# A change to a kernel

A Trainium2 kernel in Tile. Each change is traced through the code before it is run; then its result is given, and at the end why.

## The reference

~~~python
import jax, jax.numpy as jnp
from jax import lax
import numpy as np
D_MODEL = 2048
BATCH = 1
SEQ = 256
DEPTH = 1
FOX_HEADS = 8
FOX_HD = 128
FOX_WIDTH = FOX_HEADS * FOX_HD
Q_BLOCK = 128
MLSTM_HEADS = 4
MLSTM_DQK = 128
MLSTM_DV = 256
MLSTM_QK_WIDTH = MLSTM_HEADS * MLSTM_DQK
MLSTM_V_WIDTH = MLSTM_HEADS * MLSTM_DV
MLSTM_CHUNK = 64
D_FF = 5632
CONV_W = 3
EPS = 1e-6
OFF_FQ = 0
OFF_FK = OFF_FQ + FOX_WIDTH
OFF_FV = OFF_FK + FOX_WIDTH
OFF_FF = OFF_FV + FOX_WIDTH
OFF_MQ = OFF_FF + FOX_HEADS
OFF_MK = OFF_MQ + MLSTM_QK_WIDTH
OFF_MV = OFF_MK + MLSTM_QK_WIDTH
OFF_MO = OFF_MV + MLSTM_V_WIDTH
OFF_MI = OFF_MO + MLSTM_V_WIDTH
OFF_MF = OFF_MI + MLSTM_HEADS
OFF_GA = OFF_MF + MLSTM_HEADS
OFF_GM = OFF_GA + D_MODEL
D_IN = OFF_GM + D_MODEL
kernel_name = "hybrid_fox_mlstm_convffn"
def rmsnorm(x, g):
    x32 = x.astype(jnp.float32)
    y = x32 * lax.rsqrt(jnp.mean(x32 * x32, axis=-1, keepdims=True) + EPS)
    return (y * g.astype(jnp.float32)).astype(x.dtype)
def forgetting_attention(q, k, v, log_f):
    B, S, H, D = q.shape
    F = jnp.cumsum(log_f, axis=1).transpose(0, 2, 1)
    scale = D ** -0.5
    outs = []
    for blk in range(S // Q_BLOCK):
        q0, q1 = blk * Q_BLOCK, (blk + 1) * Q_BLOCK
        qb = q[:, q0:q1].astype(jnp.float32)
        kb = k[:, :q1].astype(jnp.float32)
        vb = v[:, :q1]
        logits = jnp.einsum('bqhd,bkhd->bhqk', qb, kb) * scale
        logits = logits + F[:, :, q0:q1, None] - F[:, :, None, :q1]
        q_pos = q0 + jnp.arange(Q_BLOCK)
        k_pos = jnp.arange(q1)
        causal = k_pos[None, :] <= q_pos[:, None]
        logits = jnp.where(causal, logits, -jnp.inf)
        p = jax.nn.softmax(logits, axis=-1)
        outs.append(jnp.einsum('bhqk,bkhd->bqhd', p.astype(vb.dtype), vb))
    return jnp.concatenate(outs, axis=1)
def mlstm_chunkwise(q, k, v, i_pre, log_f):
    B, S, H, DK = q.shape
    DV = v.shape[-1]
    L = MLSTM_CHUNK
    NC = S // L
    f32 = jnp.float32
    def chunks(a):
        return a.astype(f32).reshape(B, NC, L, H, a.shape[-1]).transpose(1, 0, 3, 2, 4)
    def gchunks(a):
        return a.astype(f32).reshape(B, NC, L, H).transpose(1, 0, 3, 2)
    qc = chunks(q) * (DK ** -0.5)
    kc, vc = chunks(k), chunks(v)
    ic, fc = gchunks(i_pre), gchunks(log_f)
    causal = jnp.tril(jnp.ones((L, L), dtype=bool))
    def step(carry, inp):
        C, n, m = carry
        qt, kt, vt, it, ft = inp
        b = jnp.cumsum(ft, axis=-1)
        dlog = b[..., :, None] - b[..., None, :] + it[..., None, :]
        dlog = jnp.where(causal, dlog, -jnp.inf)
        inter = b + m[..., None]
        m_row = jnp.maximum(inter, dlog.max(axis=-1))
        s = jnp.einsum('bhtd,bhsd->bhts', qt, kt) * jnp.exp(dlog - m_row[..., None])
        inter_w = jnp.exp(inter - m_row)
        num = inter_w[..., None] * jnp.einsum('bhtd,bhde->bhte', qt, C) + jnp.einsum('bhts,bhse->bhte', s, vt)
        den = inter_w * jnp.einsum('bhtd,bhd->bht', qt, n) + s.sum(axis=-1)
        h = num / jnp.maximum(jnp.abs(den), jnp.exp(-m_row))[..., None]
        bL = b[..., -1]
        w_log = bL[..., None] - b + it
        m_new = jnp.maximum(bL + m, w_log.max(axis=-1))
        decay = jnp.exp(bL + m - m_new)
        ws = jnp.exp(w_log - m_new[..., None])
        C_new = decay[..., None, None] * C + jnp.einsum('bhs,bhsd,bhse->bhde', ws, kt, vt)
        n_new = decay[..., None] * n + jnp.einsum('bhs,bhsd->bhd', ws, kt)
        return (C_new, n_new, m_new), h
    init = (jnp.zeros((B, H, DK, DV), f32), jnp.zeros((B, H, DK), f32), jnp.zeros((B, H), f32))
    _, hs = lax.scan(step, init, (qc, kc, vc, ic, fc))
    return hs.transpose(1, 0, 3, 2, 4).reshape(B, S, H, DV).astype(v.dtype)
def causal_dwconv(u, w, b):
    S = u.shape[1]
    up = jnp.pad(u, ((0, 0), (CONV_W - 1, 0), (0, 0)))
    out = b
    for j in range(CONV_W):
        out = out + up[:, j:j + S] * w[j]
    return out
def setup_inputs(seed: int = 0) -> dict:
    key = jax.random.key(seed)
    ks = jax.random.split(key, 20)
    nrm = lambda k, shape, s: jax.random.normal(k, shape, jnp.float32) * s
    L = DEPTH
    return {
        "x": nrm(ks[0], (BATCH, SEQ, D_MODEL), 1.0),
        "norm1_g": 1.0 + nrm(ks[1], (L, D_MODEL), 0.1),
        "w_in": nrm(ks[2], (L, D_MODEL, D_IN), D_MODEL ** -0.5),
        "fox_f_bias": jnp.linspace(1.0, 4.0, FOX_HEADS, dtype=jnp.float32)[None] + nrm(ks[3], (L, FOX_HEADS), 0.1),
        "q_norm_g": 1.0 + nrm(ks[4], (L, FOX_HD), 0.1),
        "k_norm_g": 1.0 + nrm(ks[5], (L, FOX_HD), 0.1),
        "m_i_bias": nrm(ks[6], (L, MLSTM_HEADS), 0.1),
        "m_f_bias": jnp.linspace(3.0, 6.0, MLSTM_HEADS, dtype=jnp.float32)[None] + nrm(ks[7], (L, MLSTM_HEADS), 0.1),
        "m_norm_g": 1.0 + nrm(ks[8], (L, MLSTM_HEADS, MLSTM_DV), 0.1),
        "w_proj_a": nrm(ks[9], (L, FOX_WIDTH, D_MODEL), FOX_WIDTH ** -0.5),
        "w_proj_m": nrm(ks[10], (L, MLSTM_V_WIDTH, D_MODEL), MLSTM_V_WIDTH ** -0.5),
        "w_out": nrm(ks[11], (L, D_MODEL, D_MODEL), D_MODEL ** -0.5),
        "norm2_g": 1.0 + nrm(ks[12], (L, D_MODEL), 0.1),
        "w_up": nrm(ks[13], (L, D_MODEL, 2 * D_FF), D_MODEL ** -0.5),
        "conv_w": nrm(ks[14], (L, CONV_W, 2 * D_FF), CONV_W ** -0.5),
        "conv_b": nrm(ks[15], (L, 2 * D_FF), 0.02),
        "w_down": nrm(ks[16], (L, D_FF, D_MODEL), D_FF ** -0.5),
    }
def reference(x, norm1_g, w_in, fox_f_bias, q_norm_g, k_norm_g, m_i_bias, m_f_bias,
              m_norm_g, w_proj_a, w_proj_m, w_out, norm2_g, w_up, conv_w, conv_b, w_down):
    B, S, _ = x.shape
    for l in range(DEPTH):
        h = rmsnorm(x, norm1_g[l])
        z = jnp.einsum('bsd,de->bse', h, w_in[l])
        fq = rmsnorm(z[..., OFF_FQ:OFF_FK].reshape(B, S, FOX_HEADS, FOX_HD), q_norm_g[l])
        fk = rmsnorm(z[..., OFF_FK:OFF_FV].reshape(B, S, FOX_HEADS, FOX_HD), k_norm_g[l])
        fv = z[..., OFF_FV:OFF_FF].reshape(B, S, FOX_HEADS, FOX_HD)
        f_logf = jax.nn.log_sigmoid((z[..., OFF_FF:OFF_MQ] + fox_f_bias[l]).astype(jnp.float32))
        a_out = forgetting_attention(fq, fk, fv, f_logf).reshape(B, S, FOX_WIDTH)
        mq = z[..., OFF_MQ:OFF_MK].reshape(B, S, MLSTM_HEADS, MLSTM_DQK)
        mk = z[..., OFF_MK:OFF_MV].reshape(B, S, MLSTM_HEADS, MLSTM_DQK)
        mv = z[..., OFF_MV:OFF_MO].reshape(B, S, MLSTM_HEADS, MLSTM_DV)
        m_o = jax.nn.sigmoid(z[..., OFF_MO:OFF_MI]).reshape(B, S, MLSTM_HEADS, MLSTM_DV)
        m_ipre = (z[..., OFF_MI:OFF_MF] + m_i_bias[l]).astype(jnp.float32)
        m_logf = jax.nn.log_sigmoid((z[..., OFF_MF:OFF_GA] + m_f_bias[l]).astype(jnp.float32))
        hm = mlstm_chunkwise(mq, mk, mv, m_ipre, m_logf)
        m_out = (rmsnorm(hm, m_norm_g[l]) * m_o).reshape(B, S, MLSTM_V_WIDTH)
        g_a = jax.nn.sigmoid(z[..., OFF_GA:OFF_GM])
        g_m = jax.nn.sigmoid(z[..., OFF_GM:D_IN])
        merged = (g_a * jnp.einsum('bse,ed->bsd', a_out, w_proj_a[l])
                  + g_m * jnp.einsum('bse,ed->bsd', m_out, w_proj_m[l]))
        x = x + jnp.einsum('bsd,de->bse', merged, w_out[l])
        h2 = rmsnorm(x, norm2_g[l])
        u = causal_dwconv(jnp.einsum('bsd,df->bsf', h2, w_up[l]), conv_w[l], conv_b[l])
        u_gate, u_val = u[..., :D_FF], u[..., D_FF:]
        x = x + jnp.einsum('bsf,fd->bsd', jax.nn.silu(u_gate) * u_val, w_down[l])
    return x
_drawn_inputs = setup_inputs
def setup_inputs(seed=0):
    import zlib
    import numpy as np
    out = dict(_drawn_inputs(seed))
    spreads = {}
    factors = {'q_norm_g': 3.284, 'k_norm_g': 2.945, 'm_i_bias': 200.0, 'conv_b': 4.05}
    for name, (base, spread) in spreads.items():
        noise = np.random.default_rng([zlib.crc32(name.encode()), seed]).standard_normal(out[name].shape)
        drawn = base * np.exp(spread * noise) if base else spread * noise
        out[name] = __import__('jax').numpy.asarray(drawn.astype(out[name].dtype))
    for name, factor in factors.items():
        out[name] = (out[name] * factor).astype(out[name].dtype)
    return out
~~~

## The kernel

This version passes the check below. Parts that the changes do not touch are left out, as marked.

~~~python
from contextlib import ExitStack
import numpy as np
import concourse.bass as bass
import concourse.tile as tile
from concourse import mybir
from concourse._compat import with_exitstack
from concourse.masks import make_causal_mask, make_identity, make_upper_triangular
F32 = mybir.dt.float32
F32R = mybir.dt.float32r
BF16 = mybir.dt.bfloat16
AF = mybir.ActivationFunctionType
ALU = mybir.AluOpType
AX = mybir.AxisListType
P = 128
D = 2048
S = 256
KD = D // P
FH, FD = 8, 128
MH, MDK, MDV = 4, 128, 256
FOXW = FH * FD
MW = MH * MDV
DFF = 5632
NF = DFF // P
EPS = 1e-6
BIG = 1e30
NG = 16
MOG = (348, 346, 346)
PLAIN = "p" * 8
G_PAIRS = "pSpSpSpp"
WO_PAIRS = "pSpSpSpp"
Y_PAIRS = "p" + "SZpSZSp" * 2 + "SZpSZpp"
N_S = len(Y_PAIRS) - Y_PAIRS.count("p")
C_G1, C_G2, C_QG, C_KG, C_MG, C_CONV = 0, 16, 32, 33, 34, 42
CST = C_CONV + 2 * NF * 4
class Lazy:
    def __init__(self, f):
        self.f = f
    def __getitem__(self, i):
        return self.f(i)
@with_exitstack
def trunk(ctx: ExitStack, tc: tile.TileContext, a):
    nc = tc.nc
    const = ctx.enter_context(tc.tile_pool(name="const", bufs=1))
    wpool = ctx.enter_context(tc.tile_pool(name="wpool", bufs=3))
    big = ctx.enter_context(tc.tile_pool(name="big", bufs=1))
    work = ctx.enter_context(tc.tile_pool(name="work", bufs=2))
    dram = ctx.enter_context(tc.tile_pool(name="dram", bufs=1, space=bass.MemoryType.DRAM))
    psacc = ctx.enter_context(tc.tile_pool(name="psacc", bufs=4, space=bass.MemoryType.PSUM))
    psaux = ctx.enter_context(tc.tile_pool(name="psaux", bufs=4, space=bass.MemoryType.PSUM))
    def acc_tile(name):
        return psacc.tile([P, 512], F32, tag="acc", name=name)
    def aux_tile(name):
        return psaux.tile([P, 512], F32, tag="aux", name=name)
    def a8(name, shape, dtype=F32):
        return big.tile([P, *shape], dtype, tag="a8", bufs=14, name=name)
    def scratch(name, shape, tag="w2k", bufs=4):
        return work.tile(shape, F32, tag=tag, bufs=bufs, name=name)
    def junk_tile(n):
        return work.tile([P, 512], BF16, tag="junk", bufs=1, name="junk")[:, :n]
    def small(name, shape, bufs=4):
        return work.tile(shape, F32, tag=f"s_{name}", bufs=bufs, name=name)
    chunks, subs_of = [], []
    def add_chunk(ap, n, pieces=None):
        at = 0
        for kind in pieces or (n // 2, n):
            own = isinstance(kind, str)
            subs_of.append((len(chunks), kind if own else "part", None if own else slice(at, kind)))
            at = at if own else kind
        chunks.append((ap, n, ap.tensor.name))
    def add_b(ap, n):
        for i in range(ap.shape[0]):
            add_chunk(ap[i], 4 * n)
# ... lines 73 to 75 left out
    z_sums = []
    def add_pairs(ap, patterns):
        for i, kind in enumerate("".join(patterns)):
            if kind == "Z":
                t = dram.tile([P, 2048], F32, name=f"t{len(z_sums)}")
                z_sums.append((t, ap[i]))
                add_chunk(ap[i][:, 512:], 1536, (1024, 1536))
                add_chunk(t, 2048)
            else:
                add_chunk(ap[i], 2048, ("b", "b21", "t13", "t24") if kind == "S" else None)
    def sums_in_dram(i):
        t, w = z_sums[i]
        q = lambda x, n: x[:, n * 512 : (n + 1) * 512]
        b12, b11, b22, b21 = (q(w, n) for n in range(4))
        put_to = lambda o, x: lambda: nc.gpsimd.dma_start(o, x)
        add_to = lambda o, x: lambda: nc.gpsimd.dma_start(o, x, accum_op=ALU.add)
        return [
            put_to(
                t[:, :1024].rearrange("p (i c) -> p i c", i=2),
                b12.unsqueeze(1).to_broadcast([P, 2, 512]),
            ),
            add_to(t[:, :1024], w[:, 512:1536]),
            put_to(q(t, 2), q(t, 0)), add_to(q(t, 2), b22),
            put_to(q(t, 3), q(t, 2)), add_to(q(t, 3), b21),
        ]
    for name in ("w_fox", "w_mqk", "w_mv"):
        add_b(a[name], 512)
    add_pairs(a["w_g"], [PLAIN] + [G_PAIRS] * 3)
    add_b(a["w_p"], 512)
    add_pairs(a["w_out"], [WO_PAIRS] * 2)
    n = len(subs_of)
    add_b(a["w_up"], 512)
    subs_of[n + 1], subs_of[n + 2] = subs_of[n + 2], subs_of[n + 1]
    add_pairs(a["w_dn"], [Y_PAIRS] * 2)
    raws, subs, s_tiles, last_of = {}, {}, {"of": None}, {}
    n_chunk = len(chunks)
    def load_chunk(i, part=None):
        if i >= n_chunk or (i in raws and part != 1):
            return
        src, n, _ = chunks[i]
        if i not in raws:
            raws[i] = wpool.tile([P, 2048], F32, tag="raw", bufs=3, name=f"raw{i}")
        c = slice(0, n) if part is None else slice(part * n // 2, (part + 1) * n // 2)
        nc.sync.dma_start(raws[i][:, c], src[:, c])
    def split_sub(j):
        if j >= len(subs_of) or j in subs:
            return
        i, kind, cols = subs_of[j]
        load_chunk(i)
        if j < KD:
            put(hT[j][:, 0, :], hT[j][:, 1, :], xT[j], cst[:, C_G1 + j : C_G1 + j + 1])
        n = 512 if kind == "b21" else cols.stop - cols.start if cols else chunks[i][1] // 2
        raw, sums = raws[i], s_tiles.get("sums")
        if kind == "part":
            src = raw[:, cols]
        elif kind == "b":
            src = raw[:, 512:1536]
            if s_tiles["of"] != chunks[i][2]:
                s_tiles["of"] = chunks[i][2]
                s_tiles["sums"] = a8(f"sums{i}", [2048])
            sums = s_tiles["sums"]
            with tc.issue_after(last_of["wl"].ins):
                nc.vector.tensor_tensor(
                    sums[:, :1024].rearrange("p (i c) -> p i c", i=2),
                    raw[:, :512].unsqueeze(1).to_broadcast([P, 2, 512]),
                    src.rearrange("p (i c) -> p i c", i=2), ALU.add,
                )
        elif kind == "b21":
            src = raw[:, 1536:]
            nc.vector.tensor_tensor(sums[:, 1024:1536], raw[:, 1024:1536], sums[:, :512], ALU.add)
        elif kind == "t13":
            src = sums[:, :1024]
            nc.vector.tensor_tensor(sums[:, 1536:], raw[:, 1536:], sums[:, 1024:1536], ALU.add)
        else:
            src = sums[:, 1024:]
        wh = wpool.tile([P, 1024], F32R, tag="wh", bufs=4, name=f"wh{j}")
        wl = wpool.tile([P, 1024], F32R, tag="wl", bufs=4, name=f"wl{j}")
        nc.scalar.activation(wh[:, :n], src, AF.Copy)
        last_of["wl"] = nc.vector.tensor_tensor(
            wl[:, :n], src, wh[:, :n].bitcast(F32), ALU.subtract
        )
        subs[j] = (wh[:, :n], wl[:, :n])
    state = {"sub": 0}
    def next_sub(ahead=2):
        j = state["sub"]
        state["sub"] = j + 1
        i = subs_of[j][0]
        for c in range(i, i + 3):
            load_chunk(c)
        for q in range(j, j + ahead):
            split_sub(q)
        return subs.pop(j)
    tasks = []
    def run_tasks(n):
        for _ in range(min(n, len(tasks))):
            tasks.pop(0)()
    def put(hi, lo, src, scale=None):
        if scale is None:
            nc.scalar.activation(hi, src, AF.Copy)
            return nc.vector.tensor_tensor(lo, src, hi.bitcast(F32), ALU.subtract)
        else:
            nc.scalar.activation(hi, src, AF.Copy, scale=scale)
            nc.vector.scalar_tensor_tensor(
                out=lo, in0=src, scalar=scale, in1=hi.bitcast(F32), op0=ALU.mult, op1=ALU.subtract
            )
    def operand(name, n=KD):
        ts = [a8(f"{name}{i}", [4, 2, S], F32R) for i in range((n + 3) // 4)]
        return [ts[k // 4][:, k % 4] for k in range(n)], [
            ts[m // 2][:, 2 * (m % 2) : 2 * (m % 2) + 2] for m in range(n // 2)
        ]
    def put_pair(pair, src):
        return put(pair[:, :, 0, :], pair[:, :, 1, :], src.rearrange("p (k s) -> p k s", k=2))
    def put_sums(src, dst, keep):
        a11, a21, a12, a22 = (src[:, i * P : (i + 1) * P] for i in range(4))
        n = 4 if keep else 3
        sv = scratch("sv", [P, n * P])
        s2, s3, s4 = (sv[:, i * P : (i + 1) * P] for i in range(3))
        s1 = sv[:, 3 * P :] if keep else a21
        nc.vector.tensor_tensor(s3, a11, a21, ALU.subtract)
        nc.vector.tensor_tensor(s1, a21, a22, ALU.subtract)
        nc.vector.tensor_tensor(s2, s1, a11, ALU.subtract)
        nc.vector.tensor_tensor(s4, a12, s2, ALU.add)
        put(dst[0], dst[1], sv)
    def mm(out, lhsT, rhs, start, stop):
        last_of["mm"] = nc.tensor.matmul(out, lhsT, rhs, start=start, stop=stop)
    def product_b(outs, act, k, wh, wl, first, last):
        for tok in range(2):
            t = slice(tok * P, (tok + 1) * P)
            for o, w in zip(outs[tok], wh):
                mm(o, act[k][:, 1, t], w, first, False)
            for o, w in zip(outs[tok], wh):
                mm(o, act[k][:, 0, t], w, False, False)
            for o, w in zip(outs[tok], wl):
                mm(o, act[k][:, 0, t], w, False, last)
    def block_b(name, act, n_k, n, k0=0, per_chunk=1, pool=acc_tile):
        outs = [[pool(f"{name}_{tok}")[:, :n]] for tok in range(2)]
        for k in range(0, n_k, 2):
            wh, wl = next_sub()
            for q in range(2):
                ws = slice(q * n, (q + 1) * n)
                product_b(
                    outs, act, k0 + k + q, [wh[:, ws]], [wl[:, ws]],
                    k + q == 0, k + q == n_k - 1,
                )
            if k % 4 == 2:
                run_tasks(per_chunk)
        return [o[0] for o in outs]
    def products_a(z, act, ks, wh, wl, first, last):
        for q in range(0, len(ks), 2):
            two = [(slice(i * P, (i + 1) * P), act[ks[i]]) for i in (q, q + 1)]
            for i, (ws, x) in enumerate(two):
                mm(z, wh[:, ws], x.rearrange("p l s -> p (l s)"), first and q + i == 0, False)
            for i, (ws, x) in enumerate(two):
                mm(z[:, :S], wl[:, ws], x[:, 0, :], False, last and q + i == len(ks) - 1)
    def half_a(z, act, s, tasks_per_sub=1):
        wh, wl = next_sub()
        products_a(z, act, range(8 * s, 8 * s + 8), wh, wl, s == 0, s == 1)
        run_tasks(tasks_per_sub)
    def block_a(name, act, pool=acc_tile):
        z = pool(name)
        for s in range(2):
            half_a(z, act, s)
        return z
    def s_block(name, pairs, s_ops, pattern, pools, dst, add=True, per_piece=0):
        q = [[pools[0](f"{name}q{tok}{h}") for h in range(2)] for tok in range(2)]
        ps, late, left = {}, [], len(pattern) - pattern.count("p")
        n_s = left
        def prod(out, x, w, c, first, last):
            wh, wl = w[0][:, c * 512 : (c + 1) * 512], w[1][:, c * 512 : (c + 1) * 512]
            mm(out, x[1], wh, first, False)
            mm(out, x[0], wh, False, False)
            mm(out, x[0], wl, False, last)
        def piece():
            w = next_sub(4)
            for _ in range(min(2, len(late))):
                late.pop(0)()
            run_tasks(per_piece)
            return w
        def tt(o, x, y, op=ALU.add):
            late.append(lambda: nc.vector.tensor_tensor(o, x, y, op))
        for m, kind in enumerate(pattern):
            def op(i, tok):
                t = slice(tok * P, (tok + 1) * P)
                return pairs[m][:, i, 0, t], pairs[m][:, i, 1, t]
            if kind == "p":
                last = m == len(pattern) - 1
                ws = [piece(), piece()] if last else []
                todo = (
                    [(i, tok, h) for h in range(2) for tok in range(2) for i in range(2)] if last
                    else [(i, tok, h) for i in range(2) for h in range(2) for tok in range(2)]
                )
                for i, tok, h in todo:
                    if i == len(ws):
                        ws.append(piece())
                    prod(q[tok][h], op(i, tok), ws[i], 1 - h, m == 0 and i == 0, last and i == 1)
                continue
            first, last = left == n_s, left == 1
            left -= 1
            s1, s2, s3, s4 = s_ops[m]
            w = piece()
            if first:
                ps = {i: pools[1](f"{name}p{i}") for i in (1, 5, 7, 6)}
            prod(ps[1], op(0, 0), w, 0, first, last)
            prod(q[0][1], s4, w, 1, False, False)
            prod(q[0][0], op(1, 0), piece(), 0, False, False)
            w = piece()
            prod(ps[5], s1, w, 0, first, last)
            prod(ps[7], s3, w, 1, first, last)
            w = piece()
            prod(ps[6], s2, w, 0, first, last)
            prod(q[1][0], op(1, 1), w, 1, False, False)
            if not last:
                continue
            c11, c12, c21, c22 = (dst(tok, h) for tok in range(2) for h in range(2))
            u2 = scratch("u2", [P, 512])
            if add:
                u3 = scratch("u3", [P, 512])
                late.append(lambda: nc.scalar.activation(u2, ps[1], AF.Copy))
                tt(c11, c11, ps[1])
                tt(u2, u2, ps[6])
# ... lines 296 to 300 left out
                tt(c22, c22, u3)
            else:
                late.append(lambda: nc.scalar.activation(c11, ps[1], AF.Copy))
                tt(u2, c11, ps[6])
                tt(c21, u2, ps[7])
                tt(c12, ps[5], u2, ALU.subtract)
                tt(c22, ps[5], c21, ALU.subtract)
        for f in late:
            f()
        return q
    def halves_added(z):
        t = scratch("sum", [P, S], tag="u1k", bufs=5)
        nc.scalar.activation(t, z[:, S:], AF.Copy)
        nc.vector.tensor_tensor(t, t, z[:, :S], ALU.add)
        return t
    cst = const.tile([P, CST], F32, name="cst")
    rows = const.tile([P, NG], F32, name="rows")
    nc.scalar.dma_start(cst[:, :C_CONV], a["cst"][:, :C_CONV])
    xts = [a8(f"xT{i}", [8, S]) for i in range(2)]
    xT = [xts[k // 8][:, k % 8] for k in range(KD)]
    hT, hT_pairs = operand("hT")
    def load_first(i):
        nc.sync.dma_start(
            xts[i // 4][:, 2 * (i % 4) : 2 * (i % 4) + 2, :], a["xT"][:, 2 * i : 2 * i + 2, :]
        )
        load_chunk(i, 0)
        load_chunk(i, 1)
# ... lines 328 to 332 left out
    for _ in range(9):
        nc.tensor.matmul(ps_warm, warm[:, :P], warm, start=True, stop=True)
    first = small("first", [P, 1], 1)
    nc.vector.memset(first, 0.0)
    nc.scalar.activation(first, first, AF.Square)
    ident = const.tile([P, P], F32, name="ident")
    identb = const.tile([P, P], BF16, name="identb")
    upper = const.tile([P, P], F32, name="upper")
    ones = const.tile([P, P], F32, name="ones")
    mhalf = const.tile([P, 8], F32, name="mhalf")
    seen = const.tile([P, 1], F32, name="seen")
    mask_qk = const.tile([P, P], BF16, name="mask_qk")
    mask_st = const.tile([P, P], BF16, name="mask_st")
    sel = const.tile([3 * 32, FH, P], BF16, name="sel")
    nFT = const.tile([3 * 32, S], BF16, name="nFT")
    MT = const.tile([3 * 32, S], BF16, name="MT")
    def when_there(x):
        return nc.gpsimd.tensor_copy(seen, x[:, :1].bitcast(F32))
    def make_constants():
# ... lines 352 to 369 left out
    def bf16_parts(parts, rest):
        for i, p in enumerate(parts):
            nc.vector.tensor_copy(p, rest)
            if i < 2:
                nc.vector.tensor_tensor(rest, rest, p, ALU.subtract)
    def rsqrt_mean(out, ss, n, tmp):
        nc.vector.tensor_scalar(tmp, ss, 1.0 / n, EPS, ALU.mult, ALU.add)
        nc.gpsimd.tensor_tensor(out, tmp, mhalf[:, : out.shape[1]], ALU.pow)
    rb = const.tile([P, S], F32, name="rb")
    r1, r2 = const.tile([P, 2], F32, name="r1"), const.tile([P, 2], F32, name="r2")
    def add_squares(ss, x):
        nc.scalar.activation(junk_tile(512), x, AF.Square, accum_out=ss)
    def norm(r, ss, n):
        t, v = small("ss", [P, 2], 1), small("v", [P, 2], 1)
        nc.vector.tensor_reduce(t, ss, AX.X, ALU.add)
        rsqrt_mean(r, t, n, v)
    def as_rows(r):
        dg = scratch("dg", [P, S], tag="u1k", bufs=5)
        for tok in range(2):
            nc.vector.tensor_scalar_mul(dg[:, tok * P : (tok + 1) * P], ident, r[:, tok : tok + 1])
        ps = aux_tile("ps_rb")
        mm(ps[:, :S], ones, dg, True, True)
        nc.scalar.activation(rb, ps[:, :S], AF.Copy)
    og = a8("og", [2, MW])
    g16 = const.tile([P, 2, NG], F32, name="g16")
    def gate_evac(z, n, at, c0):
        for tok in range(2):
            r = r1[:, tok : tok + 1]
            if c0:
                nc.vector.scalar_tensor_tensor(
                    out=g16[:, tok, :], in0=z[tok][:, :NG], scalar=r, in1=rows, op0=ALU.mult,
                    op1=ALU.add,
                )
            nc.scalar.activation(og[:, tok, at : at + n - c0], z[tok][:, c0:n], AF.Sigmoid, scale=r)
    xt = [a8(f"xt{tok}", [D]) for tok in range(2)]
    ss1 = const.tile([P, 2, 4], F32, name="ss1")
    z = [[acc_tile(f"mog{c}_{tok}")[:, :n] for c, n in enumerate(MOG[:2])] for tok in range(2)]
    for k in range(KD):
        wh, wl = next_sub()
# ... lines 409 to 427 left out
    at4 = const.tile([P, 2, MH], F32, name="at4")
    em = const.tile([P, 2, MH], F32, name="em")
    logf = const.tile([P, 2, 12], F32, name="logf")
    Fs = const.tile([P, 2, 12], F32, name="Fs")
# ... lines 432 to 450 left out
    def gates_b():
# ... lines 452 to 457 left out
        partb = work.tile([P, 3, 2, FH], BF16, tag="partb", bufs=1, name="partb")
# ... lines 459 to 465 left out
        for tok in range(2):
# ... lines 467 to 472 left out
    def gates_c():
        ps = aux_tile("ps_M")
        for tok in range(2):
            mm(ps[:, tok * MH : (tok + 1) * MH], rowM[:, tok * P : (tok + 1) * P],
               ident[:MH, :MH], True, True)
        bf16_parts([MT[32 * i : 32 * i + MH, :] for i in range(3)], rowM)
        m = small("m", [P, 2, MH], 1)
        nc.vector.tensor_tensor(
            m, Fs[:, :, FH:12], ps[:, : 2 * MH].rearrange("p (t h) -> p t h", h=MH), ALU.add
        )
        nc.scalar.activation(em, m, AF.Exp, scale=-1.0)
# ... lines 484 to 487 left out
    mv = big.tile([P, 2, MH, MDV + 2], F32, tag="mv", name="mv")
    nc.gpsimd.memset(mv[:, :, :, MDV:], 1.0)
    def transpose4(src, name):
        ps = aux_tile(name)
        for i in range(4):
            nc.tensor.transpose(ps[:, i * P : (i + 1) * P], src[:, i * P : (i + 1) * P], ident)
        return ps.rearrange("p (i s) -> p i s", i=4)
    def qk_evac(z, dst, b, gcol, scale, name):
        for tok in range(2):
            r = r1[:, tok : tok + 1]
# ... lines 498 to 511 left out
            def finish(tok=tok, qn=qn):
                ps = transpose4(qn, f"ps_{name}{b}{tok}")
                g = cst[:, gcol : gcol + 1]
                out = dst[:, 4 * b : 4 * b + 4, tok * P : (tok + 1) * P]
                nc.vector.tensor_scalar(out, ps, g, scale, ALU.mult, ALU.mult)
# ... lines 517 to 524 left out
    def whole(pair):
        v = scratch("gv", [P, 2, S])
        nc.vector.tensor_tensor(
            v, pair[:, :, 0, :].bitcast(F32), pair[:, :, 1, :].bitcast(F32), ALU.add
        )
        return v
    def normalised(m):
        v = whole(hT_pairs[m])
        nc.vector.tensor_tensor(v, v, rb.unsqueeze(1).to_broadcast([P, 2, S]), ALU.mult)
        put_pair(hN_pairs[m], v.rearrange("p k s -> p (k s)"))
    def gate_sums(m):
        i = g_sums.index(m)
        if i % 2 == 0:
            g_ops["tile"] = a8(f"gs{i}", [2, 2, 512], F32R)
        t, v = g_ops["tile"][:, i % 2], whole(hN_pairs[m])
        put_sums(v.rearrange("p k s -> p (k s)"), (t[:, 0], t[:, 1]), True)
        g_ops[m] = [
            (t[:, 0, c * P : (c + 1) * P], t[:, 1, c * P : (c + 1) * P]) for c in (3, 0, 1, 2)
        ]
    tasks.extend([lambda m=m: normalised(m) for m in range(KD // 2)])
    for b in range(2):
        z = block_b(f"fv{b}", hT, KD, 512)
        for tok in range(2):
# ... lines 548 to 552 left out
    def fox0(h):
        ps = aux_tile(f"ps_s{h}")
        for q0, n, o in ((0, P, 0), (P, S, P)):
            out = ps[:, o : o + n]
            mm(out, qT[:, h, q0 : q0 + P], kT[:, h, :n], True, False)
            mm(out, sel[:, h, :], nFT[:, :n], False, False)
            mm(ps[:, o + q0 : o + q0 + P], identb, mask_qk, False, True)
        live["s", h] = ps
# ... lines 561 to 573 left out
    def fox2(h):
        p = live.pop(("p", h))
        ps = aux_tile(f"ps_t{h}")
        for i in range(3):
            nc.tensor.transpose(ps[:, i * P : (i + 1) * P], p[:, i * P : (i + 1) * P], ident)
        pT = scratch("pT", [P, 512])
        nc.vector.tensor_copy(pT[:, P : 2 * P], ps[:, P : 2 * P])
        nc.vector.tensor_copy(pT[:, 0:P], ps[:, 0:P])
        nc.vector.tensor_copy(pT[:, 2 * P : 3 * P], ps[:, 2 * P : 3 * P])
        live["pT", h] = pT
    def fox3(h):
        pT = live.pop(("pT", h))
        ps = aux_tile(f"ps_o{h}")
        e = slice(h * FD, (h + 1) * FD)
        mm(ps[:, :S], fv[:, 0, e], pT[:, :S], True, False)
        mm(ps[:, P:S], fv[:, 1, e], pT[:, S : S + P], False, True)
        put(am[h][:, 0, :], am[h][:, 1, :], ps[:, :S])
    def pipelined(stages, n):
        for t in range(n + len(stages) - 1):
            for i in range(len(stages) - 1, -1, -1):
                if 0 <= t - i < n:
                    tasks.append(lambda f=stages[i], h=t - i: f(h))
    pipelined((fox0, fox1, fox2, fox3), FH)
    for dst, scale, name in ((mqT, MDK**-0.5, "mq"), (mkT, 1.0, "mk")):
        for h in range(MH):
            t = halves_added(block_a(f"{name}{h}", hT))
            nc.vector.scalar_tensor_tensor(
                out=dst[:, h, :], in0=t, scalar=scale, in1=rb, op0=ALU.mult, op1=ALU.mult
            )
    for b in range(2):
        z = block_b(f"mv{b}", hT, KD, 512, per_chunk=2)
        for tok in range(2):
            nc.scalar.activation(
                mv[:, tok, 2 * b : 2 * b + 2, :MDV],
                z[tok].rearrange("p (h e) -> p h e", h=2), AF.Copy, scale=r1[:, tok : tok + 1],
            )
    def ml0(h):
        ps, pm = aux_tile(f"ps_ks{h}"), aux_tile(f"ps_km{h}")
        for s0, n, o in ((0, S, 0), (P, P, S)):
            mm(ps[:, o : o + n], mkT[:, h, s0 : s0 + P], mqT[:, h, s0 : s0 + n], True, True)
            mm(pm[:, o : o + n], sel[:, h, :], MT[:, s0 : s0 + n], True, False)
            mm(pm[:, o : o + P], identb, mask_st, False, True)
        live["ks", h] = (ps, pm)
    def ml1(h):
        ps, pm = live.pop(("ks", h))
        w = scratch("wt", [P, 512])
        for i, sl in enumerate((slice(0, S), slice(S, S + P))):
            nc.scalar.activation(
                w[:, sl], pm[:, sl], AF.Exp, bias=at4[:, i, h : h + 1], scale=-1.0
            )
        nc.vector.tensor_tensor(w[:, : S + P], w[:, : S + P], ps[:, : S + P], ALU.mult)
        live["wt", h] = w
    def ml2(h):
        w = live.pop(("wt", h))
        n = MDV + 2
        out = [aux_tile(f"ps_n{h}{tok}") for tok in range(2)]
        mm(out[0][:, :n], w[:, :P], mv[:, 0, h, :], True, True)
        mm(out[1][:, :n], w[:, P:S], mv[:, 0, h, :], True, False)
        mm(out[1][:, :n], w[:, S : S + P], mv[:, 1, h, :], False, True)
        live["n", h] = out
    def ml3(h):
# ... lines 635 to 637 left out
        for tok in range(2):
            t = slice(tok, tok + 1)
            den = out[tok][:, MDV : MDV + 1]
            nc.vector.tensor_copy(v[:, t], den)
        nc.vector.scalar_tensor_tensor(
            out=dn, in0=v, scalar=-1.0, in1=v, op0=ALU.mult, op1=ALU.max
        )
        nc.vector.tensor_tensor(dn, dn, em[:, :, h], ALU.max)
        nc.vector.reciprocal(dn, dn)
        for tok in range(2):
            t = slice(tok, tok + 1)
            junk = junk_tile(MDV)
            nc.scalar.activation(
# ... lines 651 to 654 left out
        for tok in range(2):
# ... lines 656 to 661 left out
    def ml4(h):
        mo = live.pop(("mo", h))
        ps = aux_tile(f"ps_mt{h}")
        for tok in range(2):
            for i in range(2):
                nc.tensor.transpose(
                    ps[:, i * S + tok * P : i * S + (tok + 1) * P],
                    mo[:, tok * MDV + i * P : tok * MDV + (i + 1) * P], ident,
                )
        for i in range(2):
            c, k = C_MG + 2 * h + i, FH + 2 * h + i
            put(am[k][:, 0, :], am[k][:, 1, :], ps[:, i * S : (i + 1) * S], cst[:, c : c + 1])
    pipelined((ml0, ml1, ml2, ml3, ml4), MH)
    def ml4_last():
        with tc.issue_after(last_of["mm"].ins):
            ml4(MH - 1)
    tasks[-1:] = [*(lambda m=m: gate_sums(m) for m in g_sums), ml4_last]
    gates = []
    for b in range(4):
        gt = a8(f"gate{b}", [2, 1024])
        pools = (acc_tile, aux_tile) if b % 2 == 0 else (aux_tile, acc_tile)
        dst = lambda tok, h, gt=gt: gt[:, tok, h * 512 : (h + 1) * 512]
        q = s_block(f"g{b}", hN_pairs, g_ops, G_PAIRS if b else PLAIN, pools, dst, False, 2)
        if b == 0:
            run_tasks(len(tasks))
        for h in range(2):
            for tok in range(2):
                v, z = dst(tok, h), q[tok][h]
                if b:
                    nc.vector.tensor_tensor(v, v, z, ALU.add)
                nc.scalar.activation(v, v if b else z, AF.Sigmoid)
        gates.append(gt)
    mT, mT_pairs = operand("mT")
    wo_sums = [m for m, kind in enumerate(WO_PAIRS) if kind == "S"]
    wo_tile = a8("ws", [2, 2, 3 * P], F32R)
    wo_tiles = [wo_tile[:, 0], wo_tile[:, 1], big.tile([P, 2, 3 * P], F32R, tag="mv", name="ws2")]
    wo_ops = {}
    def merged_pair(m, ms):
        ps = (aux_tile if m < 6 else acc_tile)(f"ps_m{m}")
        for i in range(2):
            for tok in range(2):
                c = (2 * m + i) % 4 * P
                nc.tensor.transpose(
                    ps[:, i * S + tok * P : i * S + (tok + 1) * P], ms[tok][:, c : c + P], ident
                )
        if m not in wo_sums:
            put_pair(mT_pairs[m], ps)
            return
        v = scratch("mv", [P, 512])
        nc.scalar.activation(v, ps, AF.Copy)
        t = wo_tiles[wo_sums.index(m)]
        put_sums(v, (t[:, 0], t[:, 1]), False)
        put_pair(mT_pairs[m], v)
        wo_ops[m] = [(mT_pairs[m][:, 0, 0, P:], mT_pairs[m][:, 0, 1, P:])] + [
            (t[:, 0, c * P : (c + 1) * P], t[:, 1, c * P : (c + 1) * P]) for c in range(3)
        ]
    for b in range(4):
        if b % 2 == 0:
            mg = a8(f"mg{b}", [2, 2, 512])
        ms = [mg[:, b % 2, tok] for tok in range(2)]
        c = slice(b % 2 * 512, (b % 2 + 1) * 512)
        for g in range(2):
            z = block_b(f"p{g}{b}", am, 8, 512, k0=8 * g)
            for tok in range(2):
                gt = gates[2 * g + b // 2][:, tok, c]
                if g == 0:
                    nc.vector.tensor_tensor(ms[tok], z[tok], gt, ALU.mult)
                else:
                    t = scratch("mt", [P, 512])
                    nc.vector.tensor_tensor(t, z[tok], gt, ALU.mult)
                    nc.vector.tensor_tensor(ms[tok], ms[tok], t, ALU.add)
        tasks.extend([lambda m=m, ms=ms: merged_pair(m, ms) for m in (2 * b, 2 * b + 1)])
    x2 = [a8(f"x2{tok}", [D]) for tok in range(2)]
    xs = dram.tile([P, 2, D], F32, name="xs")
    for tok in range(2):
        nc.gpsimd.dma_start(x2[tok], a["x"][tok * P : (tok + 1) * P, :])
    h2, _ = operand("h2")
    ss2 = const.tile([P, 2, 4], F32, name="ss2")
    def transposed(k):
        ps = (aux_tile if k < KD // 2 else acc_tile)(f"ps_h{k}")
        for i in range(2):
            for tok in range(2):
                nc.tensor.transpose(
                    ps[:, i * S + tok * P : i * S + (tok + 1) * P],
                    x2[tok][:, (k + i) * P : (k + i + 1) * P], ident,
                )
        for i in range(2):
            c = C_G2 + k + i
            put(h2[k + i][:, 0, :], h2[k + i][:, 1, :], ps[:, i * S : (i + 1) * S], cst[:, c : c + 1])
    for b in range(2):
        pools = (aux_tile, acc_tile) if b == 0 else (acc_tile, aux_tile)
        dst = lambda tok, h, b=b: x2[tok][:, b * 1024 + h * 512 : b * 1024 + (h + 1) * 512]
        if b == 1:
            late_tasks = list(tasks)
            tasks.clear()
        q = s_block(f"wo{b}", mT_pairs, wo_ops, WO_PAIRS, pools, dst, True, 1 - b)
        if b == 1:
            for f in late_tasks:
                f()
        for h in range(2):
            for tok in range(2):
                v = dst(tok, h)
                nc.vector.tensor_tensor(v, v, q[tok][h], ALU.add)
                add_squares(ss2[:, tok, 2 * b + h : 2 * b + h + 1], v)
        for tok in range(2):
            c = slice(b * 1024, (b + 1) * 1024)
            nc.gpsimd.dma_start(xs[:, tok, c], x2[tok][:, c])
        tasks.extend([lambda k=k: transposed(k) for k in range(8 * b, 8 * b + 8, 2)])
    g_tiles, g_pairs = operand("ghl", NF)
    s_dram = dram.tile([P, N_S * 6 * P], F32R, name="s_dram")
    ubuf = [const.tile([P, S + 2], F32, name=f"u{i}") for i in range(3)]
    for u in ubuf:
        nc.gpsimd.memset(u[:, :2], 0.0)
    def up_evac(f, z):
        u = ubuf[f % 3]
        t = halves_added(z)
        nc.vector.tensor_tensor(u[:, 2:], t, rb, ALU.mult)
        w = [cst[:, C_CONV + 4 * f + i : C_CONV + 4 * f + i + 1] for i in range(4)]
        t = scratch("t", [P, S], tag="u1k", bufs=5)
        nc.scalar.activation(t, u[:, 2:], AF.Identity, scale=w[2], bias=w[3])
        for i in (1, 0):
            nc.vector.scalar_tensor_tensor(
                out=t, in0=u[:, i : i + S], scalar=w[i], in1=t, op0=ALU.mult, op1=ALU.add
            )
        return t
    ups = [aux_tile(f"up{i}") for i in range(2)]
    half_a(ups[0], h2, 0, 2)
    tasks.extend([lambda: norm(r2, ss2, D), lambda: as_rows(r2)])
    half_a(ups[1], h2, 0, 2)
    half_a(ups[0], h2, 1)
    half_a(ups[1], h2, 1)
    n_s = 0
    for j in range(NF):
        for i in range(2):
            z = ups[i] if j == 0 else block_a(f"up{2 * j + i}", h2, aux_tile)
            t = up_evac(2 * j + i, z)
            if i == 0:
                sg = scratch("sg", [P, S], tag="u1k", bufs=5)
                nc.scalar.activation(sg, t, AF.Silu)
        if j % 2 == 0:
            gv = scratch("gv", [P, 512])
        nc.vector.tensor_tensor(gv[:, (j % 2) * S : (j % 2 + 1) * S], sg, t, ALU.mult)
        now = [(i, j - 1 - 3 * i) for i in range(len(z_sums)) if 0 <= j - 1 - 3 * i < 6]
        if now:
            with tc.issue_after(when_there(gv[:, (j % 2) * S :]).ins):
                for i, step in now:
                    sums_in_dram(i)[step]()
        if j % 2 == 0:
            continue
        m = j // 2
        if Y_PAIRS[m] != "p":
            se = big.tile([P, 2, 3 * P], F32R, tag="mv", name=f"se{m}")
            put_sums(gv, (se[:, 0], se[:, 1]), False)
            nc.gpsimd.dma_start(
                s_dram[:, n_s * 6 * P : (n_s + 1) * 6 * P], se.rearrange("p l c -> p (l c)")
            )
            n_s += 1
        put_pair(g_pairs[m], gv)
    s_pos = [m for m, kind in enumerate(Y_PAIRS) if kind != "p"]
    ring = []
    def load_sums():
        i = len(ring) % (N_S // 2) * 12 * P
        if len(ring) < N_S:
            ring.append(a8(f"s_ops{len(ring)}", [12 * P], F32R))
            nc.gpsimd.dma_start(ring[-1], s_dram[:, i : i + 12 * P])
    def sums_of(b, m):
        g, (r, i) = g_pairs[m], divmod(s_pos.index(m) + b * N_S, 2)
        if i == 0:
            load_sums()
        at = [ring[r][:, q * P : (q + 1) * P] for q in range(6 * i, 6 * i + 6)]
        return [(g[:, 0, 0, P:], g[:, 0, 1, P:])] + [(at[c], at[3 + c]) for c in range(3)]
    load_sums()
    for b in range(2):
        pools = (acc_tile, aux_tile) if b == 0 else (aux_tile, acc_tile)
        xr = big.tile([P, 2, 1024], F32, tag="mv", name=f"xr{b}")
        c0 = b * 1024
        nc.gpsimd.dma_start(xr, xs[:, :, c0 : c0 + 1024])
        dst = lambda tok, h, xr=xr: xr[:, tok, h * 512 : (h + 1) * 512]
        y_ops = Lazy(lambda m, b=b: sums_of(b, m))
        q = s_block(f"y{b}", g_pairs, y_ops, Y_PAIRS, pools, dst)
        for h in range(2):
            for tok in range(2):
                v = dst(tok, h)
                nc.vector.tensor_tensor(v, v, q[tok][h], ALU.add)
                c = c0 + h * 512
                nc.sync.dma_start(a["out"][tok * P : (tok + 1) * P, c : c + 512], v)
def _blocks(w, n, kt=4):
    k, cols = w.shape
    w = w.reshape(k // (kt * P), kt, P, cols // n, n).transpose(3, 0, 2, 1, 4)
    return np.ascontiguousarray(w).reshape(-1, P, kt * n)
def _pairs(w):
    k, n = w.shape
    w = w.reshape(k // (2 * P), 2, P, n // 1024, 2, 512)[:, :, :, :, ::-1]
    return np.ascontiguousarray(w.transpose(3, 0, 2, 1, 4, 5)).reshape(-1, P, 2048)
def _layout(i):
    w_in = np.asarray(i["w_in"])[0]
    o = np.cumsum([0, FOXW, FOXW, FOXW, FH, MH * MDK, MH * MDK, MW, MW, MH, MH, D, D])
    part = [w_in[:, o[n] : o[n + 1]] for n in range(12)]
    fq, fk, fv, ff, mq, mk, mv, mo, mi, mf, ga, gm = part
    mog = np.concatenate([ff, mf, mi, mo], axis=1)
    x = np.asarray(i["x"])[0]
    kp = lambda v: np.asarray(v).reshape(-1, P).T
    w_up = np.asarray(i["w_up"])[0]
    halves = lambda w: np.stack(
        [w[..., :DFF].reshape(*w.shape[:-1], NF, P), w[..., DFF:].reshape(*w.shape[:-1], NF, P)],
        axis=-2,
    ).reshape(*w.shape[:-1], 2 * DFF)
    conv = np.concatenate([np.asarray(i["conv_w"])[0], np.asarray(i["conv_b"])], axis=0)
    conv = halves(conv).reshape(4, 2 * NF, P).transpose(2, 1, 0).reshape(P, -1)
    cst = np.concatenate(
        [kp(i["norm1_g"]), kp(i["norm2_g"]), kp(i["q_norm_g"]), kp(i["k_norm_g"]),
         kp(i["m_norm_g"]), conv], axis=1
    )
    rows = np.concatenate(
        [np.asarray(i[n]).reshape(1, -1) for n in ("fox_f_bias", "m_f_bias", "m_i_bias")],
        axis=1,
    )
    return {
        "x": x,
        "xT": x.reshape(S, KD, P).transpose(2, 1, 0),
# ... lines 882 to 886 left out
        "w_mqk": _blocks(np.concatenate([mq, mk], axis=1), P, kt=KD),
        "w_mv": _blocks(mv, 512),
        "w_g": _pairs(np.concatenate([ga, gm], axis=1)),
        "w_p": _blocks(np.concatenate([i["w_proj_a"][0], i["w_proj_m"][0]], axis=0), 512),
        "w_out": _pairs(np.asarray(i["w_out"])[0]),
        "w_up": _blocks(halves(w_up), P, kt=KD),
        "w_dn": _pairs(np.asarray(i["w_down"])[0]),
    }
def kernel(**inputs):
    import concourse.bacc as bacc
    from concourse.bass_utils import run_bass_kernel_spmd
    nc = bacc.Bacc("TRN2", target_bir_lowering=False, num_devices=1)
    arrays, aps = {}, {}
    for name, v in _layout(inputs).items():
        v = np.ascontiguousarray(v)
        arrays[f"in_{name}"] = v
        aps[name] = nc.dram_tensor(
            f"in_{name}", v.shape, mybir.dt.from_np(v.dtype), kind="ExternalInput"
        ).ap()
    aps["out"] = nc.dram_tensor("out_y", (S, D), F32, kind="ExternalOutput").ap()
    with tile.TileContext(nc) as tc:
        trunk(tc, aps)
    r = run_bass_kernel_spmd(nc, [arrays], core_ids=[0])
    return np.ascontiguousarray(r.results[0]["out_y"]).reshape(1, S, D)
~~~

## The check

Each version is built for the chip and then run in the instruction-level simulator with its race detector on. The run must end, and the outputs must be finite and agree with the reference within bounds. A version can fail by a data race, a semaphore race, a deadlock, NaN or inf, wrong values, a read of memory that it has not written, or a refusal by the build. The simulator fills memory that was never written with NaN and refuses most reads of bytes that still belong to an earlier tile. Tile gives a tile its slot at its first write; tiles of one tag take their slots in the order in which the code first writes them, while other ready work may be reordered; a deadlock over slots is found when the kernel is built. The race detector takes semaphore waits and drains, with what follows from them, as order. Queue order serves between TensorE's matmuls and transposes, except in the row-tile case below; on another engine it does not order a compute instruction's write after an earlier compute instruction's read, whatever the distance. It also counts as data races, when nothing orders them, two engines on one PSUM bank and 32-partition quadrant, reads included; two matmuls from different row tiles of one tiling mode into one bank and quadrant; and two Pool instructions in which different Q7 cores both read or both write the same 16 partitions, the cores being counted from each operand's start partition. A wait on an engine's compute instruction covers its earlier compute instructions. Most reads of SBUF or PSUM bytes last written under another tensor's name are refused, padding included.

## Change 1, to the kernel above

~~~diff
--- before.py
+++ after.py
@@ -28,8 +28,7 @@
 PLAIN = "p" * 8
 G_PAIRS = "pSpSpSpp"
 WO_PAIRS = "pSpSpSpp"
-Y_PAIRS = "p" + "SZpSZSp" * 2 + "SZpSZpp"
-N_S = len(Y_PAIRS) - Y_PAIRS.count("p")
+Y_PAIRS = ("p" + "SZp" * 6 + "Zpp", "ppZp" + "SZp" * 5 + "Zpp")
 C_G1, C_G2, C_QG, C_KG, C_MG, C_CONV = 0, 16, 32, 33, 34, 42
 CST = C_CONV + 2 * NF * 4
 class Lazy:
@@ -106,7 +105,7 @@
     n = len(subs_of)
     add_b(a["w_up"], 512)
     subs_of[n + 1], subs_of[n + 2] = subs_of[n + 2], subs_of[n + 1]
-    add_pairs(a["w_dn"], [Y_PAIRS] * 2)
+    add_pairs(a["w_dn"], Y_PAIRS)
     raws, subs, s_tiles, last_of = {}, {}, {"of": None}, {}
     n_chunk = len(chunks)
     def load_chunk(i, part=None):
@@ -768,7 +767,9 @@
             nc.gpsimd.dma_start(xs[:, tok, c], x2[tok][:, c])
         tasks.extend([lambda k=k: transposed(k) for k in range(8 * b, 8 * b + 8, 2)])
     g_tiles, g_pairs = operand("ghl", NF)
-    s_dram = dram.tile([P, N_S * 6 * P], F32R, name="s_dram")
+    y_seven = [[m for m, kind in enumerate(x) if kind != "p"] for x in Y_PAIRS]
+    s_at = {m: i * 6 * P for i, m in enumerate(sorted(set(y_seven[0] + y_seven[1])))}
+    s_dram = dram.tile([P, len(s_at) * 6 * P], F32R, name="s_dram")
     ubuf = [const.tile([P, S + 2], F32, name=f"u{i}") for i in range(3)]
     for u in ubuf:
         nc.gpsimd.memset(u[:, :2], 0.0)
@@ -790,7 +791,6 @@
     half_a(ups[1], h2, 0, 2)
     half_a(ups[0], h2, 1)
     half_a(ups[1], h2, 1)
-    n_s = 0
     for j in range(NF):
         for i in range(2):
             z = ups[i] if j == 0 else block_a(f"up{2 * j + i}", h2, aux_tile)
@@ -809,42 +809,43 @@
         if j % 2 == 0:
             continue
         m = j // 2
-        if Y_PAIRS[m] != "p":
+        if m in s_at:
             se = big.tile([P, 2, 3 * P], F32R, tag="mv", name=f"se{m}")
             put_sums(gv, (se[:, 0], se[:, 1]), False)
-            nc.gpsimd.dma_start(
-                s_dram[:, n_s * 6 * P : (n_s + 1) * 6 * P], se.rearrange("p l c -> p (l c)")
-            )
-            n_s += 1
+            c = slice(s_at[m], s_at[m] + 6 * P)
+            nc.gpsimd.dma_start(s_dram[:, c], se.rearrange("p l c -> p (l c)"))
         put_pair(g_pairs[m], gv)
-    s_pos = [m for m, kind in enumerate(Y_PAIRS) if kind != "p"]
+    wanted = [m for x in y_seven for m in x]
     ring = []
     def load_sums():
-        i = len(ring) % (N_S // 2) * 12 * P
-        if len(ring) < N_S:
-            ring.append(a8(f"s_ops{len(ring)}", [12 * P], F32R))
-            nc.gpsimd.dma_start(ring[-1], s_dram[:, i : i + 12 * P])
+        ms = wanted[2 * len(ring) : 2 * len(ring) + 2]
+        if ms:
+            ring.append(a8(f"s_ops{len(ring)}", [2, 6 * P], F32R))
+        for i, m in enumerate(ms):
+            nc.gpsimd.dma_start(ring[-1][:, i], s_dram[:, s_at[m] : s_at[m] + 6 * P])
     def sums_of(b, m):
-        g, (r, i) = g_pairs[m], divmod(s_pos.index(m) + b * N_S, 2)
-        if i == 0:
+        g, (r, i) = g_pairs[m], divmod(y_seven[b].index(m) + b * len(y_seven[0]), 2)
+        if i == 0 or r == len(ring):
             load_sums()
-        at = [ring[r][:, q * P : (q + 1) * P] for q in range(6 * i, 6 * i + 6)]
+        at = [ring[r][:, i, q * P : (q + 1) * P] for q in range(6)]
         return [(g[:, 0, 0, P:], g[:, 0, 1, P:])] + [(at[c], at[3 + c]) for c in range(3)]
     load_sums()
     for b in range(2):
         pools = (acc_tile, aux_tile) if b == 0 else (aux_tile, acc_tile)
         xr = big.tile([P, 2, 1024], F32, tag="mv", name=f"xr{b}")
         c0 = b * 1024
-        nc.gpsimd.dma_start(xr, xs[:, :, c0 : c0 + 1024])
         dst = lambda tok, h, xr=xr: xr[:, tok, h * 512 : (h + 1) * 512]
         y_ops = Lazy(lambda m, b=b: sums_of(b, m))
-        q = s_block(f"y{b}", g_pairs, y_ops, Y_PAIRS, pools, dst)
+        tasks.extend([lambda: None] * (24 * b))
+        tasks.append(lambda xr=xr, c0=c0: nc.gpsimd.dma_start(xr, xs[:, :, c0 : c0 + 1024]))
+        q = s_block(f"y{b}", g_pairs, y_ops, Y_PAIRS[b], pools, dst, True, 1)
         for h in range(2):
             for tok in range(2):
                 v = dst(tok, h)
                 nc.vector.tensor_tensor(v, v, q[tok][h], ALU.add)
                 c = c0 + h * 512
-                nc.sync.dma_start(a["out"][tok * P : (tok + 1) * P, c : c + 512], v)
+                q_out = nc.gpsimd if b == 0 else nc.sync
+                q_out.dma_start(a["out"][tok * P : (tok + 1) * P, c : c + 512], v)
 def _blocks(w, n, kt=4):
     k, cols = w.shape
     w = w.reshape(k // (kt * P), kt, P, cols // n, n).transpose(3, 0, 2, 1, 4)
~~~

### Trace

1. Hunks in order.
 - Constants: `Y_PAIRS` becomes a tuple of two strings and `N_S` goes.
 - `add_pairs(a["w_dn"], Y_PAIRS)`: alters the chunk and sub lists, and the number of DRAM tiles `t{n}` in `z_sums`.
 - `y_seven`, `s_at`, `s_dram`: the DRAM buffer is sized by `len(s_at)`.
 - Up loop: `n_s` goes, and `se` (tag "mv") is stored at `s_at[m]`.
 - `load_sums`/`sums_of`: the ring tiles (tag a8) become `[2, 6 * P]`, filled by one DMA per pair.
 - Final loop: the `xr` load becomes a task, `s_block` gets `per_piece` 1, and the stores of b = 0 move to the gpsimd queue.

2. Lengths and kinds. The first string is 1 + 18 + 3 = 22 characters, the second 4 + 15 + 3 = 22. `w_dn` by `_pairs` has 5632/256 = 22 pieces per 1024 columns and two column blocks, so 44 entries match. First string: 6 S, 7 Z, 9 p, hence 13 seven-product pairs. Second: 5 S, 7 Z, 10 p, hence 12. `"".join(patterns)` accepts a tuple. The old string had 8 S and 6 Z, so 12 entries of `z_sums`; the new total is 14. `G_PAIRS` and `WO_PAIRS` contain no Z, so `z_sums` indices run 0 to 13.

3. Does each `s_dram` region have a writer? `y_seven[0]` is 1, 2, 4, 5, 7, 8, 10, 11, 13, 14, 16, 17, 19. `y_seven[1]` is 2, 4, 5, 7, 8, 10, 11, 13, 14, 16, 17, 19. The union has 13 members, with offsets 0 to 12 * 768. `if m in s_at:` holds for exactly those m, and each stores 768 columns. Every later read names a member of `s_at`. Closed.

4. Ring. `wanted` holds 25 numbers. The first call loads 1 and 2.
 - b = 0, m = 1: index 0, r = 0, i = 0, which loads ring[1]. m = 2: r = 0, i = 1.
 - b = 0, last, m = 19: index 12, r = 6, i = 0, which loads ring[7]. Ring[6] holds (19, 2).
 - b = 1, first, m = 2: index 13, r = 6, i = 1, and reads the second half, which belongs to m = 2.
 - b = 1, last: index 24, r = 12, i = 0. Ring[12] has one member, in half 0; `ms` is empty and nothing is appended.
 Each half read was filled. A ring tile takes 6 KiB per partition in a tag already sized by 8 KiB tiles. Two consecutive ring tiles are live at once, as with the former preload. Closed by `if i == 0 or r == len(ring)`.

5. Is `xr` read before its load? At b = 0 the load is one task. Earlier tasks have run by the end of the long up loop, since `half_a` runs at least one per sub, so the first `piece()` issues the load. `dst` results enter `late` only at the last seven-product pair, m = 19. At b = 1 there are 24 no-ops first, so the load comes at the 25th piece. The pairs m = 0 to 8 take 2+2+4+2+4+4+2+4+4 = 28 pieces, so the load falls within m = 8, well before m = 19. The "mv" slot of xr0 must be released by the b = 0 stores. Those are traced on gpsimd before xr1's load, so no cycle appears: the stores depend on vector adds that need only b = 0 products. Tile tracks the read by DMA and the later overwrite. Closed.

6. Store queue. DMA from SBUF to DRAM issued on gpsimd is a plain fp32 copy without a cast, and `out` regions are disjoint. The Trainium skill states that the issuing queues share the same engines and that order comes from completion semaphores; nothing here rests on queue order. Closed.

7. Do the 14 DRAM sums all get built? The scheduling line was not altered: `now = [(i, j - 1 - 3 * i) for i in range(len(z_sums)) if 0 <= j - 1 - 3 * i < 6]`, inside `for j in range(NF)`, with NF = 44, so j runs 0 to 43.
 - i = 0: steps 0 to 5 at j = 1 to 6.
 - i = 6: j = 19 to 24.
 - i = 11, the last before the change: j = 34 to 39.
 - i = 12: j = 37 to 42, all six.
 - i = 13: j - 40 is the step, so step 0 at j = 40, 1 at 41, 2 at 42, 3 at 43. Steps 4 and 5 would need j = 44 and 45, which do not occur.
 `if now:` stands before the `continue`, so even and odd j both count; this cannot supply the missing steps.

8. What do steps 4 and 5 write? The list in `sums_in_dram` is: 0 and 1 on columns 0:1024; 2 and 3 on `q(t, 2)`, columns 1024:1536; 4 is `put_to(q(t, 3), q(t, 2))` and 5 `add_to(q(t, 3), b21)`, columns 1536:2048. So columns 1536:2048 of `t13` have no writer. Is there another caller? The printed code calls `sums_in_dram(i)[step]()` only there, and the final-loop hunk adds only the `xr` task and no-ops. Some lines of `s_block` are left out, but they sit between the late adds of the final combination.

9. Are those columns read? `t13` belongs to the fourteenth Z, the Z of the second string's "Zpp", m = 19 in b = 1. `add_chunk(t, 2048)` registers it with n = 2048. `load_chunk` then issues `nc.sync.dma_start(raws[i][:, c], src[:, c])` with c = 0:2048, covering the 512 unwritten columns. `split_sub` with slice 1024:2048 passes them to `activation` and the subtraction. In `s_block` the fourth piece is used as `prod(q[1][0], op(1, 1), w, 1, False, False)`, whose columns 512:1024 are exactly those. The read is real and its value reaches the output of b = 1.

10. Can anything fail earlier? The twelve old positions in `z_sums` and `t12` are complete. The S pairs keep their order b, b21, t13, t24, with one `sums` tile per source name. The second string's first seven-product pair is a Z at m = 2, where `first` is `left == n_s`, so the P banks start there. The last, m = 19, has `left == 1` and closes them. Accumulation in q starts at m = 0, a "p", in both strings. No new bank sharing arises. No slot cycle was found either.

11. Weighing. The only fault found is certain on every schedule: the last DRAM sum tile lacks its fourth quarter, because the unaltered spacing of three j per sum runs past j = 43. The load of `t13` reads DRAM that was never written. The simulator's fill makes it NaN. Forecast: a read of never-written memory, with NaN as the alternative label for the same fault.

Verdict before the run: it reads memory that it has not written, or goes out of bounds (chance of passing: 3 in 100).

### Result

The version produced NaN or inf.

~~~text
NonfiniteError: t13_88 has 65536 nan elements, 25%
~~~

## Trying a fix

Step 7 found this fault. `t13` is the fourteenth sum, and 65536 = 128 × 512 elements is its never-written quarter, 25% of 128 × 2048. The repair must start that sum by j = 38; capping the start there leaves the first twelve sums' schedule untouched.

~~~diff
--- before.py
+++ after.py
@@ -802,5 +802,6 @@
             gv = scratch("gv", [P, 512])
         nc.vector.tensor_tensor(gv[:, (j % 2) * S : (j % 2 + 1) * S], sg, t, ALU.mult)
-        now = [(i, j - 1 - 3 * i) for i in range(len(z_sums)) if 0 <= j - 1 - 3 * i < 6]
+        starts = [min(1 + 3 * i, NF - 6) for i in range(len(z_sums))]
+        now = [(i, j - s) for i, s in enumerate(starts) if 0 <= j - s < 6]
         if now:
             with tc.issue_after(when_there(gv[:, (j % 2) * S :]).ins):
~~~

Sum 13 now runs steps 0 to 5 at j = 38 to 43, and sum 12 keeps j = 37 to 42, so all 14 tiles are full before the final loop traces their loads. New is only that sums 11, 12 and 13 overlap at j = 38 and 39; they write separate DRAM tiles and take no SBUF. What remains is a fault hidden behind the NaN, in the ring, the deferred `xr` load or the stores; none was found by recount. Chance of passing: 90 in 100.

The patched version gave wrong values.

~~~text
output 0 (1, 256, 2048): relative error 3.406e-02 (under 2e-2 is asked for); farthest at (0, 198, 1789): -0.18456095457077026 for 0.670024573802948
~~~

### A second try, on top of the first

The NaN is gone, so the first try's cause held; a fault it hid shows. Position (0, 198, 1789) is token half 1 in b = 1. With `keep` False, `s1 = a21` makes `put_sums` write a21 - a22 over a21 in `gv`, and `put_pair(g_pairs[m], gv)` stores that. Only a seven-product pair may read it so. The change makes m = 1 an "S" in b = 0 and a "p" in b = 1, whose `op(0, 1)` wants a21 and gets a21 - a22. The repair must give both: four sums go to DRAM, 8 * P columns per pair, and `g_pairs` keeps a21. Rebuilding a21 between blocks would add rounding. `wo_ops` shares the in-place write, but both its blocks use one `WO_PAIRS`; `gate_sums` passes True.

~~~diff
--- before.py
+++ after.py
@@ -769,6 +769,6 @@
     g_tiles, g_pairs = operand("ghl", NF)
     y_seven = [[m for m, kind in enumerate(x) if kind != "p"] for x in Y_PAIRS]
-    s_at = {m: i * 6 * P for i, m in enumerate(sorted(set(y_seven[0] + y_seven[1])))}
-    s_dram = dram.tile([P, len(s_at) * 6 * P], F32R, name="s_dram")
+    s_at = {m: i * 8 * P for i, m in enumerate(sorted(set(y_seven[0] + y_seven[1])))}
+    s_dram = dram.tile([P, len(s_at) * 8 * P], F32R, name="s_dram")
     ubuf = [const.tile([P, S + 2], F32, name=f"u{i}") for i in range(3)]
     for u in ubuf:
@@ -812,7 +812,7 @@
         m = j // 2
         if m in s_at:
-            se = big.tile([P, 2, 3 * P], F32R, tag="mv", name=f"se{m}")
-            put_sums(gv, (se[:, 0], se[:, 1]), False)
-            c = slice(s_at[m], s_at[m] + 6 * P)
+            se = big.tile([P, 2, 4 * P], F32R, tag="mv", name=f"se{m}")
+            put_sums(gv, (se[:, 0], se[:, 1]), True)
+            c = slice(s_at[m], s_at[m] + 8 * P)
             nc.gpsimd.dma_start(s_dram[:, c], se.rearrange("p l c -> p (l c)"))
         put_pair(g_pairs[m], gv)
@@ -822,13 +822,13 @@
         ms = wanted[2 * len(ring) : 2 * len(ring) + 2]
         if ms:
-            ring.append(a8(f"s_ops{len(ring)}", [2, 6 * P], F32R))
+            ring.append(a8(f"s_ops{len(ring)}", [2, 8 * P], F32R))
         for i, m in enumerate(ms):
-            nc.gpsimd.dma_start(ring[-1][:, i], s_dram[:, s_at[m] : s_at[m] + 6 * P])
+            nc.gpsimd.dma_start(ring[-1][:, i], s_dram[:, s_at[m] : s_at[m] + 8 * P])
     def sums_of(b, m):
-        g, (r, i) = g_pairs[m], divmod(y_seven[b].index(m) + b * len(y_seven[0]), 2)
+        r, i = divmod(y_seven[b].index(m) + b * len(y_seven[0]), 2)
         if i == 0 or r == len(ring):
             load_sums()
-        at = [ring[r][:, i, q * P : (q + 1) * P] for q in range(6)]
-        return [(g[:, 0, 0, P:], g[:, 0, 1, P:])] + [(at[c], at[3 + c]) for c in range(3)]
+        at = [ring[r][:, i, q * P : (q + 1) * P] for q in range(8)]
+        return [(at[c], at[4 + c]) for c in (3, 0, 1, 2)]
     load_sums()
     for b in range(2):
~~~

`gv` stays whole, so every "p" reads the true a21 and every seven-product pair reads s1 from its ring tile, in the order (3, 0, 1, 2) that `gate_sums` uses. A ring tile becomes 2 * 8 * 128 * 4 = 8 KiB, exactly the a8 size; `se` takes 4 KiB of the "mv" slot and `sv` its full 2 KiB. No tile is added and no first write moves. The remaining risk is a further value fault. Chance of passing: 93 in 100.

The patched version passed the check.

The run confirms both repairs together; the version was not run on a chip. The patch cures both faults. "must start that sum by j = 38" is too strict: its last steps could also be issued after the up loop. It gives up some space and traffic: each stored pair grows from 6 * P to 8 * P columns, and s1 is read from DRAM instead of from `g_pairs`. The capped start was tested alone only as far as the wrong values.

## Why change 1 failed

Two rules decide the case, both from the code; the NaN fill comes from the check.

First, a sum in DRAM is complete only if all six of its steps fall on trips of `for j in range(NF)`. The pacing line, which the change left alone, gives sum i its last step at j = 3 * i + 6. The old strings made 12 sums, the last ending at j = 39, so four trips were spare. Fourteen sums would need j = 45.

Second, an operand overwritten by one of its sums serves only readers that want the sum. `put_sums` with `keep` False is safe for a pair that every block treats as a seven-product pair. The single `Y_PAIRS`, used by both blocks, protected this before the change. Two strings that differ at m = 1 broke it.

A chip would be harmed by either fault (not run). The fourth quarter of t13 holds stale DRAM bytes, which feed `prod(q[1][0], op(1, 1), w, 1, False, False)`. The overwritten a21 is plain arithmetic, and gives wrong values there too.

The trace in hindsight. The cause of the first message was reached; steps 7 and 8 decided it, with step 9 showing that the bytes are read. Step 11 and the verdict missed the label: the run reported a `NonfiniteError`, which step 11 kept as its alternative.

The trace missed the second fault, which the NaN hid until the sums were complete. Step 2 counted the kinds and step 3 listed m = 1 in `y_seven[0]` only, but neither asked what b = 1, where m = 1 is a "p", reads from `g_pairs[1]`. Step 3 closed the reads of `s_dram`, and step 10 looked at order and banks; the in-place `s1 = a21` was not opened.

The counts of steps 2 to 5 hold: 13 and 12 seven-product pairs, 25 numbers in `wanted` (13 tiles in `ring`), 28 pieces through m = 8. Step 8 set aside the left-out lines of `s_block` on a guess about their content; the runs agree with it. The patched version keeps the `xr` task and the gpsimd stores as the change wrote them, and its pass bears out steps 5 and 6.

To carry over. When a change lengthens a list whose work is paced by another loop's index, compute the last entry's last step against that loop's last trip, even if the pacing line itself is not in the diff. When it lets two blocks treat one item differently, check that what is stored for the item still serves both kinds of reader, in-place writes included.
